# A change to a kernel

A Trainium2 kernel in Tile. Each change is traced through the code before it is run; then its result is given, and at the end why.

## The inputs

From the reference program:

~~~python
D_MODEL = 1024
BATCH = 1
SEQ = 2048
DEPTH = 1
DEC_BATCH = 8
DEC_SEQ = 1
PAST_LEN = 2048
PAGE_SIZE = 128
N_META = 16
BLOCK = 128
HEAD_DIM = 64
SSD_WIDTH = 3 * D_MODEL // 8
SSD_HEADS = SSD_WIDTH // HEAD_DIM
SSD_GROUPS = 2
SSD_STATE = 128
SSD_CONV = 4
SSD_XBC = SSD_WIDTH + 2 * SSD_GROUPS * SSD_STATE
SB_WIDTH = 3 * D_MODEL // 8
SB_HEADS = SB_WIDTH // HEAD_DIM
SB_BIAS_INIT = -6.0
RG_WIDTH = D_MODEL // 4
RG_BLOCKS = 4
RG_BLOCK_DIM = RG_WIDTH // RG_BLOCKS
RG_CONV = 4
RG_C = 8.0
MIX_WIDTH = SSD_WIDTH + SB_WIDTH + RG_WIDTH
IN_COLS = 2 * SSD_WIDTH + 2 * SSD_GROUPS * SSD_STATE + SSD_HEADS + 3 * SB_WIDTH + 2 * RG_WIDTH
D_FF = 2816
FFN_CONV = 3
EPS = 1e-6
kernel_name = 'hymba_ssd_stickbreak_rglru_convffn_step'
_first_inputs = setup_inputs
_narrow_inputs = setup_inputs
~~~

The reference program's inputs, by name, type and shape:

~~~text
x_prompt: float32 [1, 2048, 1024]
x_sample: float32 [8, 1, 1024]
cache_k: float32 [1, 160, 128, 6, 64]
cache_v: float32 [1, 160, 128, 6, 64]
page_table: int32 [8, 16]
state_ssm: float32 [1, 8, 6, 64, 128]
state_ssm_conv: float32 [1, 8, 3, 896]
state_rg: float32 [1, 8, 256]
state_rg_conv: float32 [1, 8, 3, 256]
state_ffn_conv: float32 [1, 8, 2, 2816]
meta_tokens: float32 [16, 1024]
norm1: float32 [1, 1024]
w_in: float32 [1, 1024, 2950]
ssd_conv_w: float32 [1, 4, 896]
ssd_conv_b: float32 [1, 896]
ssd_dt_bias: float32 [1, 6]
ssd_a_log: float32 [1, 6]
ssd_d: float32 [1, 6]
ssd_norm: float32 [1, 384]
q_norm: float32 [1, 64]
k_norm: float32 [1, 64]
sb_bias: float32 [1, 6]
sb_out_norm: float32 [1, 384]
rg_conv_w: float32 [1, 4, 256]
rg_conv_b: float32 [1, 256]
rg_wa: float32 [1, 4, 64, 64]
rg_ba: float32 [1, 4, 64]
rg_wx: float32 [1, 4, 64, 64]
rg_bx: float32 [1, 4, 64]
rg_lambda: float32 [1, 256]
rg_out_norm: float32 [1, 256]
w_out: float32 [1, 1024, 1024]
norm2: float32 [1, 1024]
w_up: float32 [1, 1024, 5632]
ffn_conv_w: float32 [1, 3, 2816]
ffn_conv_b: float32 [1, 2816]
w_down: float32 [1, 2816, 1024]
~~~

## The kernel

This version passes the check below. Parts that the changes do not touch are left out, as marked.

~~~python
from contextlib import ExitStack
import concourse.bass as bass
import concourse.tile as tile
from concourse import mybir
from concourse.bass import ds
from concourse.masks import make_identity
F32 = mybir.dt.float32
F32R = mybir.dt.float32r
I32 = mybir.dt.int32
BF16 = mybir.dt.bfloat16
AF = mybir.ActivationFunctionType
ALU = mybir.AluOpType
AX = mybir.AxisListType
PSUM = bass.MemoryType.PSUM
DRAM = bass.MemoryType.DRAM
D = 1024
NK = 8
T = 2064
NMETA = 16
NQ = 4
CH = 512
TAIL = 16
SOFF = 32
SMALL = 40
WL = CH + SMALL
SCOL = CH + SOFF
NB = 8
H = 6
HD = 64
FF = 2816
NF = 22
EPS = 1e-6
NPAGE = 16
C_ERF = 0.044715
C_TANH = 0.7978845608028654
def build(tc, a, o):
    nc = tc.nc
    ctx = ExitStack()
    with ctx:
        cp = ctx.enter_context(tc.tile_pool(name="cp", bufs=1))
        wp = ctx.enter_context(tc.tile_pool(name="wp", bufs=1))
        tp = ctx.enter_context(tc.tile_pool(name="tp", bufs=1))
        pm = ctx.enter_context(tc.tile_pool(name="pm", bufs=1, space=PSUM))
        dp = ctx.enter_context(tc.tile_pool(name="dp", bufs=1, space=DRAM))
        cnt = [0]
        def mk(pool, shape, dt, tag, bufs):
            cnt[0] += 1
            t = pool.tile(list(shape), dt, tag=tag, name=f"{tag}_{cnt[0]}", bufs=bufs)
            return t
        def const(shape, dt, tag):
            return mk(cp, shape, dt, tag, 1)
        NMM, NSD = 5, 3
        def psm():
            return mk(pm, [128, 512], F32, "mm", NMM)
        def pss():
            return mk(pm, [128, 512], F32, "sd", NSD)
        NT, NU, NB3 = 8, 17, 3
        def tmp(shape, dt=F32, tag="t", bufs=NT):
            return mk(tp, shape, dt, tag, bufs)
        def ut(dt=F32):
            return mk(tp, [128, 516], dt, "u", NU)
        def b3(shape, dt=F32):
            return mk(tp, shape, dt, "b3", NB3)
        ident = const([128, 128], F32, "ident")
        make_identity(nc, ident)
        ii = const([128, 64], F32, "ii")
# ... lines 67 to 70 left out
        nc.gpsimd.affine_select(out=umask, in_=umask, pattern=[[1, 128]], compare_op=ALU.is_ge,
                                fill=0.0, base=0, channel_multiplier=-1)
        zcol = const([128, 1], F32, "zcol")
        nc.vector.memset(zcol, 0.0)
        tiny = const([128, 1], F32, "tiny")
        nc.vector.memset(tiny, 1e-34)
        mhalf = const([128, 30], F32, "mhalf")
        nc.vector.memset(mhalf, -0.5)
        def bcast(src, n, tag):
            t = const([128, n], F32, tag)
            nc.sync.dma_start(t, bass.AP(tensor=src.tensor, offset=src.offset, ap=[[0, 128], [1, n]]))
            return t
        def direct(src, shape, tag):
            t = const(shape, F32, tag)
            nc.sync.dma_start(t, src)
            return t
        def gain(src):
            t = mk(cp, [128, D], F32, "gain", 1)
            nc.sync.dma_start(t, bass.AP(tensor=src.tensor, offset=src.offset, ap=[[0, 128], [1, D]]))
            return t
        def dram(shape, tag):
            return mk(dp, shape, F32, tag, 1)
        def rows(t):
            return 128 if t < 4 else SMALL
        kts = [dram([2, 128, 3, CH], f"kts{c}") for c in range(NQ)]
        vts = [dram([CH, H, 128], f"vts{c}") for c in range(NQ)]
        qts = [dram([2, 128, 3, CH], f"qts{c}") for c in range(NQ)]
        ktt = dram([2, 128, 3, TAIL], "ktt")
        vtt = dram([TAIL, H, 128], "vtt")
        qtt = dram([2, 128, 3, TAIL], "qtt")
        mixd = [dram([CH, D], f"mix{c}") for c in range(NQ)]
        mixs = dram([SMALL, D], "mixs")
        zds = [[dram([rows(t), 384], f"z{c}_{t}") for t in range(4 if c < 3 else 5)] for c in range(NQ)]
        ysd = [dram([CH, 384], f"ysd{c}") for c in range(NQ)]
        def ntok(c):
            return CH if c < 3 else WL
        def ntile(c):
            return 4 if c < 3 else 5
        def cols(t):
            return t * 128, t * 128 + rows(t)
        def pieces(c):
            return [(0, CH)] if c < 3 else [(0, WL // 2), (WL // 2, WL // 2)]
        def wpart(src, shape):
            n = 1
            for s in shape[1:]:
                n *= s
            st = mk(wp, [128, 1024], F32, "ws", 2)
            hi = mk(wp, [128, 1024], F32R, "wh", 3)
            lo = mk(wp, [128, 1024], F32R, "wl", 3)
            nc.sync.dma_start(st[:, :n], src)
            nc.scalar.copy(hi[:, :n], st[:, :n])
            nc.vector.tensor_tensor(lo[:, :n], st[:, :n], hi[:, :n].bitcast(F32), ALU.subtract)
            if len(shape) == 3:
                return (hi[:, :n].rearrange("p (k c) -> p k c", k=shape[1]),
                        lo[:, :n].rearrange("p (k c) -> p k c", k=shape[1]))
            return hi[:, :n], lo[:, :n]
        def rstd(ss, n, count, tag="rs"):
            r = ss.shape[0]
            v = tmp([128, 30], F32, "rv", 4)
            nc.vector.tensor_scalar(v[:r, :n], ss, 1.0 / count, EPS, ALU.mult, ALU.add)
            w = tmp([128, 30], F32, "rw", 4)
            nc.gpsimd.tensor_tensor(w[:r, :n], v[:r, :n], mhalf[:r, :n], ALU.pow)
            return w[:r, :n]
        def to_hx(xn, r, hx, col):
            for half in range(2):
                pt = psm()
                pv = pt.rearrange("p (k t) -> p k t", k=4)
                for k in range(4):
                    kk = half * 4 + k
                    nc.tensor.transpose(pv[:, k, :r], xn[:r, kk * 128:(kk + 1) * 128], ident[:r, :r])
                hi = hx[0][:, half * 4:half * 4 + 4, col:col + r]
                lo = hx[1][:, half * 4:half * 4 + 4, col:col + r]
                nc.scalar.copy(hi, pv[:, :, :r])
                nc.vector.tensor_tensor(lo, pv[:, :, :r], hi.bitcast(F32), ALU.subtract)
        def new_hx():
            return (mk(cp, [128, NK, WL], F32R, "hxh", 1), mk(cp, [128, NK, WL], F32R, "hxl", 1))
        def rms_rows(x, r, n):
            sq = tmp([128, D], BF16)
            ss = tmp([128, 1], F32, "ss", 4)
            nc.scalar.activation(sq[:r, :n], x, AF.Square, accum_out=ss[:r])
            rs = rstd(ss[:r], 1, n)
            return rs
        def lin_T(parts_hl, hx, c):
            outs = []
            wh, wl = parts_hl
            for c0, n in pieces(c):
                p = psm()
                i = 0
                for k in range(NK):
                    for w_, h_ in ((wh, hx[0]), (wh, hx[1]), (wl, hx[0])):
                        nc.tensor.matmul(p[:, :n], w_[:, k, :], h_[:, k, c0:c0 + n],
                                         start=(i == 0), stop=(i == 3 * NK - 1))
                        i += 1
                outs.append((p, c0, n))
            return outs
        def lin_N(srcs, n, hx, c):
            ps = [psm() for _ in range(ntile(c))]
            for q, src in enumerate(srcs):
                wh, wl = wpart(src, [128, 2, n])
                for t in range(ntile(c)):
                    t0, t1 = cols(t)
                    r = rows(t)
                    for k in range(2):
                        kk = 2 * q + k
                        for j, (h_, w_) in enumerate(((hx[0], wh), (hx[0], wl), (hx[1], wh))):
                            nc.tensor.matmul(ps[t][:r, :n], h_[:, kk, t0:t1], w_[:, k, :],
                                             start=(kk == 0 and j == 0), stop=(kk == NK - 1 and j == 2))
                yield 6 * ntile(c) * n / 2.4e3
            lin_N.out = ps
# ... lines 180 to 195 left out
        cw = direct(a["ssd_conv"], [128, 7, 5], "cw")
# ... lines 197 to 227 left out
        def softplus_into(out, x, r, n, sign=1.0):
            l = log1p_exp_neg_abs(x, r, n)
            m = tmp([128, 32], F32, "sm", 12)
            nc.vector.tensor_scalar(m[:r, :n], x, sign, 0.0, ALU.mult, ALU.max)
            nc.vector.tensor_tensor(out, m[:r, :n], l[:r, :n], ALU.add)
# ... lines 233 to 237 left out
        hist = const([128, 7, 3], F32, "hist")
# ... lines 239 to 249 left out
        scv = direct(a["s_ssm_conv"], [128, 7, 3, 8], "scv")
# ... lines 251 to 253 left out
        nscv = const([128, 7, 3, 8], F32, "nscv")
# ... lines 255 to 260 left out
        def conv(outs, c, wts, j, hs, taps, samp, nsamp):
            W = ntok(c)
            nt = CH if c < 3 else CH + TAIL
            nh = taps - 1
            buf = tmp([128, WL + 3])
            acc = tmp([128, WL + 3])
            nc.vector.tensor_copy(buf[:, 0:nh], hs[:, j, :])
            for p, c0, n in outs:
                nc.scalar.copy(buf[:, nh + c0:nh + c0 + n], p[:, :n])
                nc.scalar.activation(acc[:, c0:c0 + n], p[:, :n], AF.Identity,
                                     bias=wts[:, j, taps:taps + 1], scale=wts[:, j, taps - 1:taps])
            for q in range(nh):
                nc.vector.scalar_tensor_tensor(acc[:, :nt], buf[:, q:q + nt], wts[:, j, q:q + 1], acc[:, :nt],
                                               ALU.mult, ALU.add)
            nc.vector.tensor_copy(hs[:, j, :], buf[:, nt:nt + nh])
            if c == 3:
                for q in range(nh):
                    nc.vector.scalar_tensor_tensor(acc[:, SCOL:SCOL + 8], samp[:, j, q, :], wts[:, j, q:q + 1],
                                                   acc[:, SCOL:SCOL + 8], ALU.mult, ALU.add)
                nc.vector.tensor_copy(nsamp[:, j, nh - 1, :], buf[:, nh + SCOL:nh + SCOL + 8])
            return acc
        st = {}
        def x_src(c, t):
            if t == 4:
                return a["xs40"]
            r0 = c * CH + t * 128
            return a["xp"][r0:r0 + 128, :]
        def inproj(c):
            W = ntok(c)
            nt = CH if c < 3 else CH + TAIL
            hx = new_hx()
            g1 = gain(a["norm1"])
            for t in range(ntile(c)):
                r = rows(t)
                x = mk(tp, [128, D], F32, "xst", 2)
                nc.sync.dma_start(x[:r], x_src(c, t))
                rs = rms_rows(x[:r], r, D)
                nc.vector.scalar_tensor_tensor(x[:r], x[:r], rs, g1[:r], ALU.mult, ALU.mult)
                to_hx(x, r, hx, t * 128)
                yield 1.0
            xbc = mk(cp, [128, 7, WL], F32, "xbc", 1)
            st[c, "xbc"] = xbc
            for j in range(7):
                w = wpart(a["w_inT"][j], [128, NK, 128])
                outs = lin_T(w, hx, c)
                acc = conv(outs, c, cw, j, hist, 4, scv, nscv)
                s = tmp([128, WL + 3])
                nc.scalar.activation(s[:, :W], acc[:, :W], AF.Sigmoid)
                nc.vector.tensor_tensor(xbc[:, j, :W], acc[:, :W], s[:, :W], ALU.mult)
                yield 5.2
            if c == 3:
                nc.sync.dma_start(o["sconvs"], nscv)
                nc.sync.dma_start(o["nsconv"], hist)
            yield from lin_N([a["w_dtq"][q] for q in range(4)], 390, hx, c)
            ps = lin_N.out
            dtr = mk(cp, [128, 5, H], F32, "dtr", 1)
            st[c, "dtr"] = dtr
            if c == 3:
                nc.vector.memset(dtr[:, 4, :], 0.0)
            for t in range(ntile(c)):
                r = rows(t)
                nc.vector.tensor_tensor(dtr[:r, t, :], ps[t][:r, 0:6], dtb[:r], ALU.add)
                head_rms(ps[t][:r, 6:390], r, None)
                qn = head_rms.out
                store_T(qn, r, c, t, qts[c], qtt, gq)
            yield 1.0
            for nm in ("z", "k", "v"):
                yield from lin_N([a["w_" + nm][q] for q in range(4)], 384, hx, c)
                ps = lin_N.out
                if nm == "z":
# ... lines 331 to 337 left out
                elif nm == "k":
                    for t in range(ntile(c)):
# ... lines 340 to 343 left out
                        store_T(kn, r, c, t, kts[c], ktt, None)
                else:
                    for t in range(ntile(c)):
                        r = rows(t)
                        vn = tmp([128, WL + 3])
                        nc.scalar.copy(vn[:r, :384], ps[t][:r, :384])
                        out_rows(o["nv"], o["vs"], vn, c, t)
                        vh = b3([128, H, 128], F32R)
                        vv = vn[:r, :384].rearrange("p (h d) -> p h d", h=H)
                        nc.scalar.copy(vh[:r, :, 0:64], vv)
                        nc.vector.tensor_tensor(vh[:r, :, 64:128], vv, vh[:r, :, 0:64].bitcast(F32), ALU.subtract)
                        if t < 4:
                            nc.sync.dma_start(vts[c][t * 128:(t + 1) * 128], vh.bitcast(F32))
                        else:
                            nc.sync.dma_start(vtt, vh[:TAIL].bitcast(F32))
                yield 1.0
            yield from rglru(hx, c)
        def head_rms(p, r, g):
            sq = ut()
            nc.scalar.activation(sq[:r, :384], p, AF.Square)
            ss = tmp([128, 32], F32, "sm", 12)
            nc.vector.tensor_reduce(ss[:r, :H], sq[:r, :384].rearrange("p (h d) -> p h d", h=H), axis=AX.X, op=ALU.add)
            rs = rstd(ss[:r, :H], H, HD)
            n = ut()
            nv = n[:r, :384].rearrange("p (h d) -> p h d", h=H)
            nc.vector.tensor_tensor(nv, p.rearrange("p (h d) -> p h d", h=H),
                                    rs[:, :, None].to_broadcast([r, H, HD]), ALU.mult)
            if g is not None:
                nc.vector.tensor_tensor(nv, nv, g[:r, None, :].to_broadcast([r, H, HD]), ALU.mult)
            head_rms.out = n
        def store_T(n, r, c, t, dst, dstt, scale):
            p = pss()
            for b in range(3):
                nc.tensor.transpose(p[:, b * 128:b * 128 + r], n[:r, b * 128:(b + 1) * 128], ident[:r, :r])
            hi = ut(F32R)
            lo = ut(F32R)
# ... lines 380 to 391 left out
            else:
                for j, v in enumerate((hv, lv)):
                    nc.sync.dma_start(dstt[j], v[:, :, :TAIL].bitcast(F32))
                if scale is not None:
                    qs = const([128, 3, 8], F32, "qs")
                    nc.vector.tensor_scalar(qs, pv[:, :, SOFF:SOFF + 8], scale, None, ALU.mult)
                    st["qs"] = qs
        def out_rows(dst, dsts, src, c, t):
            if t < 4:
                r0 = c * CH + t * 128
# ... lines 402 to 405 left out
        def rglru(hx, c):
            W = ntok(c)
# ... lines 408 to 470 left out
        def mix_store(y, c, t, c0, n):
            if t < 4:
                nc.sync.dma_start(mixd[c][t * 128:(t + 1) * 128, c0:c0 + n], y)
            else:
                nc.sync.dma_start(mixs[0:TAIL, c0:c0 + n], y[0:TAIL])
                nc.sync.dma_start(mixs[SOFF:SMALL, c0:c0 + n], y[SOFF:SMALL])
        def ssd(c):
            W = ntok(c)
# ... lines 479 to 487 left out
            for t in range(nt_):
# ... lines 489 to 495 left out
                E = b3([128, 780])
# ... lines 497 to 584 left out
                yield 2.0
        def ssd_sample(y, xbc, dt, dta):
            sl = slice(SCOL, SCOL + 8)
            pick = ident[0:SMALL, SOFF:SMALL]
# ... lines 589 to 608 left out
                    def col(g, n):
                        return xbc[:, 3 + 2 * k + g, SCOL + s:SCOL + s + 1].to_broadcast([128, n])
# ... lines 611 to 636 left out
        def kload(c, b, j):
            k = ut(F32R)
            sc = kts[c]
            for q in range(2):
                nc.sync.dma_start(k[q * 64:(q + 1) * 64, :CH].bitcast(F32), sc[q, j * 64:(j + 1) * 64, b, :])
            return k
        def vload(c, h):
            v = ut(F32R)[:, :512].rearrange("p (t d) -> p t d", t=4)
            nc.sync.dma_start(v.bitcast(F32), vts[c][:, h, :].rearrange("(t p) d -> p t d", p=128))
            return v
        def stick(ps, rr, nk, bias, nbias, carry, mask):
            sz = ut()
            R = ut()
# ... lines 650 to 664 left out
            return sz, nxt[:rr]
        def attention(c):
            for h in range(H):
                b, j = h // 2, h % 2
                qA = ut(F32R)
                qB = ut(F32R)
                for q in range(2):
                    for hl, qt in ((0, qA), (1, qB)):
                        nc.sync.dma_start(qt[q * 64:(q + 1) * 64, :CH].bitcast(F32), qts[c][hl, j * 64:(j + 1) * 64, b, :])
                acc = mk(pm, [128, 512], F32, "sd", NSD)
                carry = [None] * 4
                for kc in range(c, -1, -1):
                    kT = kload(kc, b, j)
                    vT = vload(kc, h)
                    diag = kc == c
                    ws = []
                    for t in range(4):
                        nk = (t + 1) * 128 if diag else CH
                        p = pss()
                        nc.tensor.matmul(p[:, :nk], qA[:, t * 128:(t + 1) * 128], kT[:, :nk], start=True, stop=False)
                        nc.tensor.matmul(p[:, :nk], qB[:, t * 128:(t + 1) * 128], kT[:, :nk], start=False, stop=True)
                        def mask(sz, sm, nk=nk):
                            d = slice(nk - 128, nk)
                            nc.gpsimd.affine_select(out=sz[:, d], in_=sz[:, d], pattern=[[-1, 128]],
                                                    compare_op=ALU.is_gt, fill=0.0, base=0, channel_multiplier=1)
                            nc.gpsimd.affine_select(out=sm[:, d], in_=sm[:, d], pattern=[[-1, 128]],
                                                    compare_op=ALU.is_gt, fill=1.0, base=0, channel_multiplier=1)
                        w, R = stick(p, 128, nk, sbb[:, h:h + 1], sbn[:, h:h + 1], carry[t], mask if diag else None)
                        carry[t] = R
                        ws.append(w)
                        yield 0.5
                    for kb in range(4):
                        q0 = kb if diag else 0
                        p = pss()
                        for t in range(q0, 4):
                            nc.tensor.transpose(p[:, t * 128:(t + 1) * 128], ws[t][:, kb * 128:(kb + 1) * 128], ident)
                        wh = ut(F32R)
                        wl = ut(F32R)
                        s = slice(q0 * 128, CH)
                        nc.scalar.copy(wh[:, s], p[:, s])
                        nc.vector.tensor_tensor(wl[:, s], p[:, s], wh[:, s].bitcast(F32), ALU.subtract)
                        first = diag and kb == 0
                        last = kc == 0 and kb == 3
                        nc.tensor.matmul(acc[:, s], vT[:, kb, :], wh[:, s], start=first, stop=False, skip_group_check=True)
                        nc.tensor.matmul(acc[:, s], vT[:, kb, :], wl[:, s], start=False, stop=last, skip_group_check=True)
                        yield 0.9
                os_ = ut()
                nc.scalar.copy(os_[:, :CH], acc)
                po = pss()
                for t in range(4):
                    nc.tensor.matmul(po[:, t * 64:(t + 1) * 64], os_[:, t * 128:(t + 1) * 128], ii, start=True, stop=True)
                on = ut()
                nc.scalar.copy(on[:, :256], po[:, :256])
                nc.sync.dma_start(ysd[c][:, h * 64:(h + 1) * 64].rearrange("(t p) d -> p t d", p=128),
                                  on[:, :256].rearrange("p (t d) -> p t d", t=4))
                yield 0.5
            for t in range(4):
                yt = ut()
                nc.sync.dma_start(yt[:, :384], ysd[c][t * 128:(t + 1) * 128, :])
                sb_norm(yt[:, :384], 128, c, t)
            yield 0.5
        def sb_norm(y, r, c, t):
            rs = rms_rows(y, r, 384)
            nc.vector.scalar_tensor_tensor(y, y, rs, gsb[:r], ALU.mult, ALU.mult)
            mix_store(y, c, t, 384, 384)
        def attention_tail():
            ysm = const([128, 384], F32, "ysm")
            nc.vector.memset(ysm, 0.0)
            qp = []
            for hl in range(2):
                q_ = b3([128, H * H * TAIL], F32R)
                nc.vector.tensor_copy(q_, zcol.to_broadcast([128, H * H * TAIL]))
                for h in range(H):
                    b, j = h // 2, h % 2
                    for q in range(2):
                        o0 = h * 96 + h * TAIL
                        nc.sync.dma_start(q_[q * 64:(q + 1) * 64, o0:o0 + TAIL].bitcast(F32), qtt[hl, j * 64:(j + 1) * 64, b, :])
                qp.append(q_)
            b96 = direct(a["b96"], [96, 1], "b96")
            nb96 = const([96, 1], F32, "nb96")
            nc.vector.tensor_scalar(nb96, b96, -1.0, None, ALU.mult)
            m96 = direct(a["m96"], [96, TAIL], "m96")
            im96 = const([96, TAIL], F32, "im96")
            nc.vector.tensor_scalar(im96, m96, -1.0, 1.0, ALU.mult, ALU.add)
            acc = pss()
            carry = None
            R_ = 96
            for kc in range(NQ, -1, -1):
                nk = CH if kc < NQ else TAIL
                p = pss()
                for h in range(H):
                    b, j = h // 2, h % 2
                    if kc < NQ:
                        kT = kload(kc, b, j)
                    else:
                        kT = ut(F32R)
                        for q in range(2):
                            nc.sync.dma_start(kT[q * 64:(q + 1) * 64, :TAIL].bitcast(F32), ktt[q, j * 64:(j + 1) * 64, b, :])
                    for hl in range(2):
                        nc.tensor.matmul(p[:R_, :nk], qp[hl][:, h * 96:(h + 1) * 96], kT[:, :nk],
                                         start=(h == 0 and hl == 0), stop=(h == H - 1 and hl == 1))
                def mask(sz, sm):
                    nc.vector.tensor_tensor(sz[:R_, :TAIL], sz[:R_, :TAIL], m96, ALU.mult)
                    nc.vector.tensor_tensor(sm[:R_, :TAIL], sm[:R_, :TAIL], im96, ALU.max)
                w, R = stick(p, R_, nk, b96, nb96, carry, mask if kc == NQ else None)
                carry = R
                nb = max(1, nk // 128)
                bk = min(nk, 128)
                pt = pss()
                for kb in range(nb):
                    nc.tensor.transpose(pt[:bk, kb * 96:(kb + 1) * 96], w[:R_, kb * bk:(kb + 1) * bk], ident[:R_, :R_])
                wh = ut(F32R)
                wl = ut(F32R)
                nc.scalar.copy(wh[:bk, :nb * 96], pt[:bk, :nb * 96])
                nc.vector.tensor_tensor(wl[:bk, :nb * 96], pt[:bk, :nb * 96], wh[:bk, :nb * 96].bitcast(F32), ALU.subtract)
                for h in range(H):
                    if kc < NQ:
                        vT = vload(kc, h)
                    else:
                        vT = ut(F32R)[:, :512].rearrange("p (t d) -> p t d", t=4)
                        nc.sync.dma_start(vT[:TAIL, 0, :].bitcast(F32), vtt[:, h, :])
                    for kb in range(nb):
                        for i, x in enumerate((wh, wl)):
                            nc.tensor.matmul(acc[:, h * TAIL:(h + 1) * TAIL], vT[:bk, kb, :],
                                             x[:bk, kb * 96 + h * TAIL:kb * 96 + (h + 1) * TAIL],
                                             start=(kc == NQ and h == 0 and i == 0), stop=(kc == 0 and kb == nb - 1 and i == 1),
                                             skip_group_check=True)
                yield 3.0
            os_ = ut()
            nc.scalar.copy(os_[:, :96], acc[:, :96])
            po = pss()
            for h in range(H):
                nc.tensor.matmul(po[:TAIL, h * 64:(h + 1) * 64], os_[:, h * TAIL:(h + 1) * TAIL], ii, start=True, stop=True)
            nc.scalar.copy(ysm[:TAIL], po[:TAIL, :384])
            yield 0.5
            qs = st["qs"]
            q2 = tmp([128, 3, 8, 2], F32, "q2", 1)
            nc.vector.memset(q2, 0.0)
            for j in range(2):
                nc.vector.tensor_copy(q2[j * 64:(j + 1) * 64, :, :, j], qs[j * 64:(j + 1) * 64])
            pti = const([1, 8 * NPAGE], I32, "pti")
            nc.sync.dma_start(pti, a["page_table"].rearrange("b n -> (b n)")[None, :])
            sall = b3([128, NPAGE, 48])
            issued = []
            def page_load(dst, src, i):
                with ExitStack() as es:
                    if len(issued) >= 4:
                        es.enter_context(tc.issue_after(issued[-4].ins))
                    v = nc.sync.value_load(pti[0:1, i:i + 1], min_val=0, max_val=a["n_pool"] - 1)
                issued.append(nc.sync.dma_start(dst, src[ds(v, 1)].rearrange("o p b k -> p (o b) k")))
            for s in range(8):
                p = pss()
                for n in range(NPAGE):
                    kp = ut()[:, :384].rearrange("p (b k) -> p b k", b=3)
                    page_load(kp, a["ckT"], s * NPAGE + n)
                    for b in range(3):
                        nc.tensor.matmul(p[:, n * 6 + 2 * b:n * 6 + 2 * b + 2], kp[:, b, :], q2[:, b, s, :], start=True, stop=True)
                    if n % 4 == 3:
                        yield 0.5
                nc.vector.tensor_copy(sall[:, :, s * 6:(s + 1) * 6], p[:, :96].rearrange("p (n h) -> p n h", h=6))
            b48 = direct(a["b48"], [48, 1], "b48")
            nb48 = const([48, 1], F32, "nb48")
            nc.vector.tensor_scalar(nb48, b48, -1.0, None, ALU.mult)
            wS = b3([128, NPAGE, 48])
            carry = None
            for kc in range(3, -1, -1):
                p = pss()
                for n in range(4):
                    nc.tensor.transpose(p[:48, n * 128:(n + 1) * 128], sall[:, kc * 4 + n, :], ident)
                w, R = stick(p, 48, CH, b48, nb48, carry, None)
                carry = R
                pt = pss()
                for n in range(4):
                    nc.tensor.transpose(pt[:, n * 48:(n + 1) * 48], w[:48, n * 128:(n + 1) * 128], ident[:48, :48])
                nc.scalar.copy(wS[:, kc * 4:kc * 4 + 4, :], pt[:, :192].rearrange("p (n s) -> p n s", n=4))
                yield 1.0
            ysT = tmp([128, 3, SMALL], F32, "ysT", 1)
            nc.vector.memset(ysT, 0.0)
            for s in range(8):
                po = pss()
                for n in range(NPAGE):
                    vp = ut()[:, :384].rearrange("p (b k) -> p b k", b=3)
                    page_load(vp, a["cv"], s * NPAGE + n)
                    for b in range(3):
                        nc.tensor.matmul(po[:, b * 2:b * 2 + 2], vp[:, b, :], wS[:, n, s * 6 + 2 * b:s * 6 + 2 * b + 2],
                                         start=(n == 0 and b == 0), stop=(n == NPAGE - 1), skip_group_check=True)
                    if n % 4 == 3:
                        yield 0.5
                pv = po[:, :6].rearrange("p (b j) -> p b j", j=2)
                for j in range(2):
                    nc.vector.tensor_copy(ysT[j * 64:(j + 1) * 64, :, SOFF + s], pv[j * 64:(j + 1) * 64, :, j])
            p = pss()
            for b in range(3):
                nc.tensor.transpose(p[:SMALL, b * 128:(b + 1) * 128], ysT[:, b, :], ident)
            nc.vector.tensor_copy(ysm[SOFF:SMALL], p[SOFF:SMALL, :384])
            sb_norm(ysm[:SMALL], SMALL, 3, 4)
            yield 0.5
        def outproj(c):
            hx = new_hx()
            xs = []
            for t in range(ntile(c)):
                r = rows(t)
                m = mk(tp, [128, D], F32, "xst", 2)
                if t < 4:
                    nc.sync.dma_start(m, mixd[c][t * 128:(t + 1) * 128, :])
                else:
                    nc.gpsimd.memset(m, 0.0)
                    nc.sync.dma_start(m[0:TAIL], mixs[0:TAIL])
                    nc.sync.dma_start(m[SOFF:SMALL], mixs[SOFF:SMALL])
                to_hx(m, r, hx, t * 128)
                x2 = mk(cp, [128, D], F32, f"x2_{t}", 1)
                nc.sync.dma_start(x2[:r], x_src(c, t))
                xs.append(x2)
                yield 1.0
            for half in range(2):
                yield from lin_N([a["w_out"][half, q] for q in range(4)], 512, hx, c)
                ps = lin_N.out
                for t in range(ntile(c)):
                    r = rows(t)
                    s = slice(half * 512, half * 512 + 512)
                    nc.vector.tensor_tensor(xs[t][:r, s], xs[t][:r, s], ps[t][:r], ALU.add)
                yield 1.0
            hx = new_hx()
            g2 = gain(a["norm2"])
            for t in range(ntile(c)):
                r = rows(t)
                rs = rms_rows(xs[t][:r], r, D)
                xn = mk(tp, [128, D], F32, "xst", 2)
                nc.vector.scalar_tensor_tensor(xn[:r], xs[t][:r], rs, g2[:r], ALU.mult, ALU.mult)
                to_hx(xn, r, hx, t * 128)
                yield 1.0
            st[c, "x2"] = xs
            st[c, "h2"] = hx
        def ffn(c):
            W = ntok(c)
            hx, xs = st[c, "h2"], st[c, "x2"]
            def up(f):
                wg = wpart(a["w_up"][0, f], [128, NK, 128])
                og = lin_T(wg, hx, c)
                g = conv(og, c, fw, f, fhist, 3, sfv, nsfv)
                s = tmp([128, WL + 3])
                nc.scalar.activation(s[:, :W], g[:, :W], AF.Sigmoid)
                nc.vector.tensor_tensor(g[:, :W], g[:, :W], s[:, :W], ALU.mult)
                yield 5.2
                wu = wpart(a["w_up"][1, f], [128, NK, 128])
                ou = lin_T(wu, hx, c)
                hi = mk(tp, [128, WL], F32R, "ah", 2)
# ... lines 912 to 947 left out
            for t in range(ntile(c)):
                if t < 4:
                    r0 = c * CH + t * 128
                    skip = NMETA if (c == 0 and t == 0) else 0
                    nc.sync.dma_start(o["y"][r0 + skip - NMETA:r0 + 128 - NMETA, :], xs[t][skip:128])
                else:
                    nc.sync.dma_start(o["y"][T - TAIL - NMETA:T - NMETA, :], xs[t][0:TAIL])
                    nc.sync.dma_start(o["ysam"], xs[t][SOFF:SMALL])
            if c == 3:
                nc.sync.dma_start(o["nffn"], fhist)
                nc.sync.dma_start(o["ffns"], nsfv)
            yield 1.0
        def run(*gens):
            for g in gens:
                for _ in g:
                    pass
        def chain(*gens):
            for g in gens:
                yield from g
        def mingle(main, side, ratio):
            m = s = 0.0
            alive = True
            for u in main:
                m += u
                while alive and s < m * ratio:
                    try:
                        s += next(side)
                    except StopIteration:
                        alive = False
            for _ in side:
                pass
        def side(c):
            yield from ssd(c)
            yield from attention(c)
            if c == 3:
                yield from attention_tail()
        def side_units(c):
            n = 1 + 4 * 4
            n += H * ((c + 1) * (2.0 + 3.6) + 0.5)
            if c == 3:
                n += 80
            return n
        FFN_U = 22 * 10.4 + 11 * 4 * 5.2
        INP_U = 4 + 7 * 5.2 + 4 * 4 * 4 + 25
        run(inproj(0))
        mingle(inproj(1), side(0), side_units(0) / INP_U * 1.1)
        run(outproj(0))
        for c in range(1, NQ):
            last = c == NQ - 1
            main = ffn(c - 1) if last else chain(ffn(c - 1), inproj(c + 1))
            mu = FFN_U + (0 if last else INP_U)
            mingle(main, side(c), side_units(c) / mu * 1.05)
            run(outproj(c))
        run(ffn(NQ - 1))
        if cnt[0] < 0:
            raise RuntimeError
_INS = {
    "xp": (T, D), "xs40": (SMALL, D), "norm1": (1, D), "norm2": (1, D), "ssd_norm": (1, 384), "sb_out_norm": (1, 384),
    "rg_out_norm": (1, 256), "q_norm": (1, HD), "k_norm": (1, HD), "ssd_dt_bias": (1, H), "ssd_a_log": (1, H), "ssd_d": (1, H),
    "sb_bias": (1, H), "ssd_conv": (128, 7, 5), "rg_conv": (128, 2, 5), "ffn_conv": (128, NF, 4), "rg_lambda": (128, 2),
    "rg_ba": (128, 2), "rg_bx": (128, 2), "rg_wa": (4, 64, 64), "rg_wx": (4, 64, 64), "s_ssm_conv": (128, 7, 3, 8),
    "s_rg_conv": (128, 2, 3, 8), "s_ffn_conv": (128, NF, 2, 8), "s_rg": (128, 2, 8), "s_ssm": (128, 8, 3, 128),
    "w_inT": (11, 128, NK, 128), "w_dtq": (4, 128, 2, 390), "w_z": (4, 128, 2, 384), "w_k": (4, 128, 2, 384),
    "w_v": (4, 128, 2, 384), "w_out": (2, 4, 128, 2, 512), "w_up": (2, NF, 128, NK, 128), "w_down": (NF, 128, D),
    "b96": (96, 1), "b48": (48, 1), "m96": (96, TAIL),
}
_FLAT = ("w_inT", "w_dtq", "w_z", "w_k", "w_v", "w_out", "w_up")
_OUTS = {
    "y": (2048, D), "ysam": (8, D), "nk": (T, 384), "nv": (T, 384), "nssm": (128, 384), "nsconv": (128, 7, 3), "nrg": (128, 2),
    "nrgconv": (128, 2, 3), "nffn": (128, NF, 2), "ks": (8, 384), "vs": (8, 384), "ssms": (128, 8, 3, 128),
    "sconvs": (128, 7, 3, 8), "rgs": (128, 2, 8), "rgconvs": (128, 2, 3, 8), "ffns": (128, NF, 2, 8),
}
def layout(inp):
# ... lines 1021 to 1025 left out
    small = np.zeros((SMALL, D), f["x_prompt"].dtype)
# ... lines 1027 to 1029 left out
    for n in ("norm1", "norm2", "ssd_norm", "sb_out_norm", "rg_out_norm", "q_norm", "k_norm", "ssd_dt_bias", "ssd_a_log",
              "ssd_d", "sb_bias"):
        c[n] = f[n]
    def taps(wt, b, nb):
        return np.concatenate([wt[0], b], 0).reshape(-1, nb, 128).transpose(2, 1, 0)
    c["ssd_conv"] = taps(f["ssd_conv_w"], f["ssd_conv_b"], 7)
# ... lines 1036 to 1039 left out
    c["rg_wa"], c["rg_wx"] = f["rg_wa"][0], f["rg_wx"][0]
    def chans(s, nb):
        return s.reshape(8, -1, nb, 128).transpose(3, 2, 1, 0)
    c["s_ssm_conv"] = chans(f["state_ssm_conv"][0], 7)
    c["s_rg_conv"] = chans(f["state_rg_conv"][0], 2)
    c["s_ffn_conv"] = chans(f["state_ffn_conv"][0], NF)
    c["s_rg"] = f["state_rg"][0].reshape(8, 2, 128).transpose(2, 1, 0)
    c["s_ssm"] = f["state_ssm"][0].reshape(8, 3, 128, 128).transpose(2, 0, 1, 3)
    cut = [384 + 128 * j for j in range(7)] + [2438, 2566, 2694, 2822]
    c["w_inT"] = np.stack([w[:, :, s:s + 128].transpose(1, 0, 2) for s in cut])
    def seg(s, n):
        return w[:, :, s:s + n].reshape(4, 2, 128, n).transpose(0, 2, 1, 3)
    c["w_dtq"], c["w_z"], c["w_k"], c["w_v"] = seg(1280, 390), seg(0, 384), seg(1670, 384), seg(2054, 384)
    c["w_out"] = f["w_out"][0].reshape(4, 2, 128, 2, 512).transpose(3, 0, 2, 1, 4)
    c["w_up"] = f["w_up"][0].reshape(NK, 128, 2, NF, 128).transpose(2, 3, 1, 0, 4)
    c["w_down"] = f["w_down"][0].reshape(NF, 128, D)
    bias = f["sb_bias"][0]
    c["b96"] = np.repeat(bias, TAIL)[:, None]
    c["b48"] = np.tile(bias, 8)[:, None]
    i = np.arange(TAIL)
    c["m96"] = np.tile((i[None, :] < i[:, None]), (H, 1)).astype(np.float32)
    ck = f["cache_k"][0]
    c["ckT"] = ck.reshape(-1, 128, 3, 128).transpose(0, 3, 2, 1)
    c["cv"] = f["cache_v"][0].reshape(-1, 128, 3, 128)
    c["page_table"] = f["page_table"]
    return {k: np.ascontiguousarray(v) for k, v in c.items()}
def unlay(r):
    import numpy as np
    def chans(s):
        return np.ascontiguousarray(s.transpose(3, 2, 1, 0).reshape(1, 8, s.shape[2], -1))
    def prompt(s):
        return np.ascontiguousarray(s.transpose(2, 1, 0).reshape(1, 1, s.shape[2], -1))
    return (
        r["y"].reshape(1, 2048, D), r["ysam"].reshape(8, 1, D), r["nk"].reshape(1, 1, T, H, HD), r["nv"].reshape(1, 1, T, H, HD),
        np.ascontiguousarray(r["nssm"].T).reshape(1, 1, H, HD, 128), prompt(r["nsconv"]),
        np.ascontiguousarray(r["nrg"].T).reshape(1, 1, 256), prompt(r["nrgconv"]), prompt(r["nffn"]),
        r["ks"].reshape(1, 8, 1, H, HD), r["vs"].reshape(1, 8, 1, H, HD),
        np.ascontiguousarray(r["ssms"].transpose(1, 2, 0, 3)).reshape(1, 8, H, HD, 128), chans(r["sconvs"]),
        np.ascontiguousarray(r["rgs"].transpose(2, 1, 0)).reshape(1, 8, 256), chans(r["rgconvs"]), chans(r["ffns"]),
    )
def program(nc, arrays):
    a, o = {}, {}
    for n, x in arrays.items():
        ap = nc.dram_tensor("in_" + n, x.shape, mybir.dt.from_np(x.dtype), kind="ExternalInput").ap()
        a[n] = ap
    for n, s in _OUTS.items():
        o[n] = nc.dram_tensor("out_" + n, s, F32, kind="ExternalOutput").ap()
    a["n_pool"] = arrays["cv"].shape[0]
    for n in _FLAT:
        v = a[n]
        lead = len(v.shape) - 3
        names = "abc"[:lead]
        a[n] = v.rearrange(" ".join(names) + " p k c -> " + " ".join(names) + " p (k c)")
    with tile.TileContext(nc) as tc:
        build(tc, a, o)
# ... lines 1095 to 1103 left out
~~~

## The check

Each version is built for the chip and then run in the instruction-level simulator with its race detector on. The run must end, and the outputs must be finite and agree with the reference within bounds. A version can fail by a data race, a semaphore race, a deadlock, NaN or inf, wrong values, a read of memory that it has not written, or a refusal by the build. The simulator fills memory that was never written with NaN and refuses most reads of bytes that still belong to an earlier tile. Tile gives a tile its slot at its first write; tiles of one tag take their slots in the order in which the code first writes them, while other ready work may be reordered; a deadlock over slots is found when the kernel is built.

## Change 1, to the kernel above

~~~diff
--- before.py
+++ after.py
@@ -298,19 +298,6 @@
                 nc.vector.scalar_tensor_tensor(x[:r], x[:r], rs, g1[:r], ALU.mult, ALU.mult)
                 to_hx(x, r, hx, t * 128)
                 yield 1.0
-            xbc = mk(cp, [128, 7, WL], F32, "xbc", 1)
-            st[c, "xbc"] = xbc
-            for j in range(7):
-                w = wpart(a["w_inT"][j], [128, NK, 128])
-                outs = lin_T(w, hx, c)
-                acc = conv(outs, c, cw, j, hist, 4, scv, nscv)
-                s = tmp([128, WL + 3])
-                nc.scalar.activation(s[:, :W], acc[:, :W], AF.Sigmoid)
-                nc.vector.tensor_tensor(xbc[:, j, :W], acc[:, :W], s[:, :W], ALU.mult)
-                yield 5.2
-            if c == 3:
-                nc.sync.dma_start(o["sconvs"], nscv)
-                nc.sync.dma_start(o["nsconv"], hist)
             yield from lin_N([a["w_dtq"][q] for q in range(4)], 390, hx, c)
             ps = lin_N.out
             dtr = mk(cp, [128, 5, H], F32, "dtr", 1)
@@ -358,6 +345,19 @@
                             nc.sync.dma_start(vtt, vh[:TAIL].bitcast(F32))
                 yield 1.0
             yield from rglru(hx, c)
+            xbc = mk(cp, [128, 7, WL], F32, "xbc", 1)
+            st[c, "xbc"] = xbc
+            for j in range(7):
+                w = wpart(a["w_inT"][j], [128, NK, 128])
+                outs = lin_T(w, hx, c)
+                acc = conv(outs, c, cw, j, hist, 4, scv, nscv)
+                s = tmp([128, WL + 3])
+                nc.scalar.activation(s[:, :W], acc[:, :W], AF.Sigmoid)
+                nc.vector.tensor_tensor(xbc[:, j, :W], acc[:, :W], s[:, :W], ALU.mult)
+                yield 5.2
+            if c == 3:
+                nc.sync.dma_start(o["sconvs"], nscv)
+                nc.sync.dma_start(o["nsconv"], hist)
         def head_rms(p, r, g):
             sq = ut()
             nc.scalar.activation(sq[:r, :384], p, AF.Square)
@@ -728,8 +728,7 @@
             nc.vector.scalar_tensor_tensor(y, y, rs, gsb[:r], ALU.mult, ALU.mult)
             mix_store(y, c, t, 384, 384)
         def attention_tail():
-            ysm = const([128, 384], F32, "ysm")
-            nc.vector.memset(ysm, 0.0)
+            ysm = st["ysm"]
             qp = []
             for hl in range(2):
                 q_ = b3([128, H * H * TAIL], F32R)
@@ -746,7 +745,7 @@
             m96 = direct(a["m96"], [96, TAIL], "m96")
             im96 = const([96, TAIL], F32, "im96")
             nc.vector.tensor_scalar(im96, m96, -1.0, 1.0, ALU.mult, ALU.add)
-            acc = pss()
+            acc = [pss(), pss()]
             carry = None
             R_ = 96
             for kc in range(NQ, -1, -1):
@@ -777,31 +776,27 @@
                 wl = ut(F32R)
                 nc.scalar.copy(wh[:bk, :nb * 96], pt[:bk, :nb * 96])
                 nc.vector.tensor_tensor(wl[:bk, :nb * 96], pt[:bk, :nb * 96], wh[:bk, :nb * 96].bitcast(F32), ALU.subtract)
-                for h in range(H):
-                    if kc < NQ:
-                        vT = vload(kc, h)
-                    else:
-                        vT = ut(F32R)[:, :512].rearrange("p (t d) -> p t d", t=4)
-                        nc.sync.dma_start(vT[:TAIL, 0, :].bitcast(F32), vtt[:, h, :])
-                    for kb in range(nb):
+                for kb in range(nb):
+                    vT = b3([128, 768], F32R)
+                    src = vts[kc][kb * 128:(kb + 1) * 128] if kc < NQ else vtt
+                    nc.sync.dma_start(vT[:bk].bitcast(F32), src.rearrange("p h d -> p (h d)"))
+                    for hf in range(2):
                         for i, x in enumerate((wh, wl)):
-                            nc.tensor.matmul(acc[:, h * TAIL:(h + 1) * TAIL], vT[:bk, kb, :],
-                                             x[:bk, kb * 96 + h * TAIL:kb * 96 + (h + 1) * TAIL],
-                                             start=(kc == NQ and h == 0 and i == 0), stop=(kc == 0 and kb == nb - 1 and i == 1),
-                                             skip_group_check=True)
+                            nc.tensor.matmul(acc[hf][:R_, :384], x[:bk, kb * 96:(kb + 1) * 96], vT[:bk, hf * 384:(hf + 1) * 384],
+                                             start=(kc == NQ and i == 0), stop=(kc == 0 and kb == nb - 1 and i == 1))
                 yield 3.0
-            os_ = ut()
-            nc.scalar.copy(os_[:, :96], acc[:, :96])
-            po = pss()
+            on = ut()
+            for hf in range(2):
+                full = ut()
+                nc.scalar.copy(full[:R_, :384], acc[hf][:R_, :384])
+                fv = full[:R_, :384].rearrange("p (h x d) -> p h x d", h=3, x=2)
+                nc.vector.tensor_tensor(on[:R_, hf * 192:(hf + 1) * 192].rearrange("p (h d) -> p h d", h=3),
+                                        fv[:, :, 0, :], fv[:, :, 1, :], ALU.add)
             for h in range(H):
-                nc.tensor.matmul(po[:TAIL, h * 64:(h + 1) * 64], os_[:, h * TAIL:(h + 1) * TAIL], ii, start=True, stop=True)
-            nc.scalar.copy(ysm[:TAIL], po[:TAIL, :384])
+                nc.sync.dma_start(ysm[:TAIL, h * 64:(h + 1) * 64], on[h * TAIL:(h + 1) * TAIL, h * 64:(h + 1) * 64])
             yield 0.5
+        def attention_sample():
             qs = st["qs"]
-            q2 = tmp([128, 3, 8, 2], F32, "q2", 1)
-            nc.vector.memset(q2, 0.0)
-            for j in range(2):
-                nc.vector.tensor_copy(q2[j * 64:(j + 1) * 64, :, :, j], qs[j * 64:(j + 1) * 64])
             pti = const([1, 8 * NPAGE], I32, "pti")
             nc.sync.dma_start(pti, a["page_table"].rearrange("b n -> (b n)")[None, :])
             sall = b3([128, NPAGE, 48])
@@ -811,17 +806,21 @@
                     if len(issued) >= 4:
                         es.enter_context(tc.issue_after(issued[-4].ins))
                     v = nc.sync.value_load(pti[0:1, i:i + 1], min_val=0, max_val=a["n_pool"] - 1)
-                issued.append(nc.sync.dma_start(dst, src[ds(v, 1)].rearrange("o p b k -> p (o b) k")))
+                issued.append(nc.sync.dma_start(dst, src[ds(v, 1)].rearrange("o p d -> p (o d)")))
             for s in range(8):
                 p = pss()
+                for b in range(3):
+                    nc.tensor.matmul(p[:, b * 128:(b + 1) * 128], qs[:, b, s:s + 1].to_broadcast([128, 128]), ident,
+                                     start=True, stop=True)
+                qb = ut()
+                nc.scalar.copy(qb[:, :384], p[:, :384])
                 for n in range(NPAGE):
-                    kp = ut()[:, :384].rearrange("p (b k) -> p b k", b=3)
-                    page_load(kp, a["ckT"], s * NPAGE + n)
-                    for b in range(3):
-                        nc.tensor.matmul(p[:, n * 6 + 2 * b:n * 6 + 2 * b + 2], kp[:, b, :], q2[:, b, s, :], start=True, stop=True)
-                    if n % 4 == 3:
-                        yield 0.5
-                nc.vector.tensor_copy(sall[:, :, s * 6:(s + 1) * 6], p[:, :96].rearrange("p (n h) -> p n h", h=6))
+                    kp = ut()[:, :384]
+                    page_load(kp, a["ck"], s * NPAGE + n)
+                    nc.vector.tensor_tensor(kp, kp, qb[:, :384], ALU.mult)
+                    nc.vector.tensor_reduce(sall[:, n, s * 6:(s + 1) * 6], kp.rearrange("p (h d) -> p h d", h=H),
+                                            axis=AX.X, op=ALU.add)
+                    yield 0.25
             b48 = direct(a["b48"], [48, 1], "b48")
             nb48 = const([48, 1], F32, "nb48")
             nc.vector.tensor_scalar(nb48, b48, -1.0, None, ALU.mult)
@@ -838,26 +837,31 @@
                     nc.tensor.transpose(pt[:, n * 48:(n + 1) * 48], w[:48, n * 128:(n + 1) * 128], ident[:48, :48])
                 nc.scalar.copy(wS[:, kc * 4:kc * 4 + 4, :], pt[:, :192].rearrange("p (n s) -> p n s", n=4))
                 yield 1.0
-            ysT = tmp([128, 3, SMALL], F32, "ysT", 1)
-            nc.vector.memset(ysT, 0.0)
+            pick = ut()[:, :8 * SMALL].rearrange("p (s r) -> p s r", s=8)
+            nc.vector.memset(pick, 0.0)
             for s in range(8):
-                po = pss()
+                nc.vector.memset(pick[:, s, SOFF + s:SOFF + s + 1], 1.0)
+            tot = ut()[:SMALL, :384]
+            for s in range(8):
+                acc = ut()[:, :384]
                 for n in range(NPAGE):
-                    vp = ut()[:, :384].rearrange("p (b k) -> p b k", b=3)
+                    vp = ut()[:, :384]
                     page_load(vp, a["cv"], s * NPAGE + n)
-                    for b in range(3):
-                        nc.tensor.matmul(po[:, b * 2:b * 2 + 2], vp[:, b, :], wS[:, n, s * 6 + 2 * b:s * 6 + 2 * b + 2],
-                                         start=(n == 0 and b == 0), stop=(n == NPAGE - 1), skip_group_check=True)
-                    if n % 4 == 3:
-                        yield 0.5
-                pv = po[:, :6].rearrange("p (b j) -> p b j", j=2)
-                for j in range(2):
-                    nc.vector.tensor_copy(ysT[j * 64:(j + 1) * 64, :, SOFF + s], pv[j * 64:(j + 1) * 64, :, j])
-            p = pss()
-            for b in range(3):
-                nc.tensor.transpose(p[:SMALL, b * 128:(b + 1) * 128], ysT[:, b, :], ident)
-            nc.vector.tensor_copy(ysm[SOFF:SMALL], p[SOFF:SMALL, :384])
-            sb_norm(ysm[:SMALL], SMALL, 3, 4)
+                    for h in range(H):
+                        hs = slice(h * 64, (h + 1) * 64)
+                        wc = wS[:, n, s * 6 + h:s * 6 + h + 1]
+                        if n == 0:
+                            nc.vector.tensor_scalar(acc[:, hs], vp[:, hs], wc, None, ALU.mult)
+                        else:
+                            nc.vector.scalar_tensor_tensor(acc[:, hs], vp[:, hs], wc, acc[:, hs], ALU.mult, ALU.add)
+                    yield 0.25
+                p = pss()
+                nc.tensor.matmul(p[:SMALL, :384], pick[:, s, :], acc, start=True, stop=True)
+                if s == 0:
+                    nc.vector.tensor_copy(tot, p[:SMALL, :384])
+                else:
+                    nc.vector.tensor_tensor(tot, tot, p[:SMALL, :384], ALU.add)
+            nc.vector.tensor_copy(st["ysm"][SOFF:SMALL], tot[SOFF:SMALL])
             yield 0.5
         def outproj(c):
             hx = new_hx()
@@ -964,41 +968,46 @@
         def chain(*gens):
             for g in gens:
                 yield from g
-        def mingle(main, side, ratio):
-            m = s = 0.0
-            alive = True
-            for u in main:
+        def mingle(*streams):
+            live = [[g, 0.0, n] for g, n in streams]
+            while live:
+                x = min(live, key=lambda e: e[1] / e[2])
+                try:
+                    x[1] += next(x[0])
+                except StopIteration:
+                    live.remove(x)
+        def take(g, n):
+            m = 0.0
+            while m < n:
+                u = next(g)
                 m += u
-                while alive and s < m * ratio:
-                    try:
-                        s += next(side)
-                    except StopIteration:
-                        alive = False
-            for _ in side:
-                pass
+                yield u
         def side(c):
             yield from ssd(c)
             yield from attention(c)
-            if c == 3:
-                yield from attention_tail()
         def side_units(c):
-            n = 1 + 4 * 4
-            n += H * ((c + 1) * (2.0 + 3.6) + 0.5)
-            if c == 3:
-                n += 80
-            return n
+            return 17 + H * ((c + 1) * (2.0 + 3.6) + 0.5)
+        def small():
+            ysm = const([128, 384], F32, "ysm")
+            nc.vector.memset(ysm, 0.0)
+            st["ysm"] = ysm
         FFN_U = 22 * 10.4 + 11 * 4 * 5.2
-        INP_U = 4 + 7 * 5.2 + 4 * 4 * 4 + 25
+        INP_U = 4 + 11 * 5.2 + 4 * 4 * 4 + 4
+        OUT_U = 70
         run(inproj(0))
-        mingle(inproj(1), side(0), side_units(0) / INP_U * 1.1)
-        run(outproj(0))
-        for c in range(1, NQ):
-            last = c == NQ - 1
-            main = ffn(c - 1) if last else chain(ffn(c - 1), inproj(c + 1))
-            mu = FFN_U + (0 if last else INP_U)
-            mingle(main, side(c), side_units(c) / mu * 1.05)
-            run(outproj(c))
-        run(ffn(NQ - 1))
+        mingle((inproj(1), INP_U), (side(0), side_units(0)))
+        mingle((inproj(2), INP_U), (side(1), side_units(1)))
+        mingle((inproj(3), INP_U), (ssd(2), 17))
+        small()
+        rest = [chain(outproj(0), ffn(0)), chain(outproj(1), ffn(1)), chain(outproj(2), ffn(2))]
+        smp = attention_sample()
+        mingle((rest[0], OUT_U + FFN_U), (chain(attention(2), ssd(3)), side_units(2) * 1.05), (take(smp, 22), 22))
+        mingle((chain(rest[1], rest[2]), 2 * (OUT_U + FFN_U)),
+               (chain(attention(3), attention_tail()), (side_units(3) + 16) * 1.05),
+               (smp, 50))
+        sb_norm(st["ysm"][:SMALL], SMALL, 3, 4)
+        run(outproj(3))
+        run(ffn(3))
         if cnt[0] < 0:
             raise RuntimeError
 _INS = {
@@ -1059,8 +1068,8 @@
     i = np.arange(TAIL)
     c["m96"] = np.tile((i[None, :] < i[:, None]), (H, 1)).astype(np.float32)
     ck = f["cache_k"][0]
-    c["ckT"] = ck.reshape(-1, 128, 3, 128).transpose(0, 3, 2, 1)
-    c["cv"] = f["cache_v"][0].reshape(-1, 128, 3, 128)
+    c["ck"] = ck.reshape(-1, 128, 384)
+    c["cv"] = f["cache_v"][0].reshape(-1, 128, 384)
     c["page_table"] = f["page_table"]
     return {k: np.ascontiguousarray(v) for k, v in c.items()}
 def unlay(r):
~~~

### Trace

1. The hunks in order.
- `inproj`: the `xbc` block (tag "xbc", 1 slot; "mm", "t", "ws"/"wh"/"wl") moves after `rglru`.
- `attention_tail`: `ysm` comes from `st["ysm"]`.
- `acc = [pss(), pss()]`: two tiles of PSUM tag "sd" instead of one.
- The V loop: `vT` is a "b3" tile [128, 768]; matmuls write `acc[hf][:96, :384]`.
- The epilogue: `on` and `full` from "u", six SBUF-to-SBUF DMAs into `ysm`.
- New generator `attention_sample`: `q2` is removed; `qb`, `kp`, `pick`, `tot`, `acc`, `vp` come from "u"; `sall` and `wS` stay on "b3".
- `mingle` takes several streams; new `take` and `small`; new order of stages.
- `layout`: `ckT` becomes `ck` [pool, 128, 384]; `cv` has the same shape.

2. Does tag "sd" have room for the new `acc`? The passing code has `NMM, NSD = 5, 3` and `pss()` returns `mk(pm, [128, 512], F32, "sd", NSD)`. Each tile is 512 × 4 B = 2 KiB per partition, one bank; 5 + 3 = 8 banks, which matches the 8 banks per partition in the Trainium skill, "PSUM — Partial Sum Buffer". So "sd" has three slots and the diff does not change that. Tile gives a slot at the first write, and releases it after the last access.

3. Trip kc = 4 (`nk = TAIL = 16`, `nb = 1`, `bk = 16`).
- `p` is first written by `matmul(p[:R_, :nk], ...)` and takes one slot. `stick` reads it.
- `pt` is first written by `transpose(pt[:bk, 0:96], w[:96, 0:16], ...)`. `w` is a "u" tile that `stick` returns.
- `acc[0]` is first written by the matmul with hf = 0, i = 0, and `acc[1]` by hf = 1, i = 0. Both are read only after the loop, by `nc.scalar.copy(full[:R_, :384], acc[hf][:R_, :384])`.
- With `p` and `pt` released, the two `acc` tiles fit. From here two of three slots are held until kc = 0 ends.

4. Trip kc = 3 (`nk = 512`, `nb = 4`), the tail taken alone. One slot is free. `p` takes it. `pt` then needs a slot, which comes only when `p` is released. The body of `stick` is left out, so its reads of `p` are not traced; it returns `sz`, a "u" tile, and the transposes read only `w`. If every read of `p` ends inside `stick`, `p` and `pt` alternate in the one free slot, and trips 2, 1, 0 repeat that. Alone, the tail's PSUM use can just be met, provided no other stream holds an "sd" tile over a yield.

5. Does another stream hold "sd" across yields in the last `mingle`? In `attention_sample` the first `p` is consumed at once by `nc.scalar.copy(qb[:, :384], p[:, :384])`; the `p`/`pt` of the kc loop are consumed before `yield 1.0`; the last `p` is written and read with no yield between. The printed `ffn` and `outproj` lines use `psm()`; part of `ffn` is left out. `attention(3)` ends before the tail starts, by `chain`. The printed lines show no PSUM cycle here.

6. Tag "b3": `NB3 = 3`. The tail allocates `q_ = b3([128, H * H * TAIL], F32R)` twice, hl = 0 and 1. Both are read by `matmul(p[:R_, :nk], qp[hl][:, h * 96:(h + 1) * 96], ...)` in every trip, down to kc = 0. They hold two slots for the whole loop. The new `vT = b3([128, 768], F32R)` needs the third from kc = 4 on. Alone it rotates in one slot. Is that slot free?

7. `attention_sample` holds "b3" tiles too. `sall` is first written by the first `tensor_reduce` and last read at kc = 0 by `transpose(p[:48, ...], sall[:, kc * 4 + n, :], ident)`. `wS` is first written at kc = 3 and read until the last page of s = 7. Its units: 8 × 16 × 0.25 = 32, then 4 × 1.0, then 32, then 0.5, total 68.5. `take(smp, 22)` uses 22, leaving 46.5 against a weight of 50.
- The attention stream has weight (`side_units(3)` + 16) × 1.05; `side_units(3)` = 17 + 6 × (4 × 5.6 + 0.5) = 154.4, so 178.92.
- `attention(3)` yields 6 × (4 × (2.0 + 3.6) + 0.5) + 0.5 = 137.9 units. The tail therefore starts at fraction 137.9 / 178.92 = 0.77.
- At 0.77 `smp` has spent about 38.5 units: 10 finish the scores, 4 the kc loop, 24.5 of the V phase, that is s = 6. `sall` is released; `wS` is live, with reads still to be written up to fraction 46.5 / 50 = 0.93.
- So at tail trip kc = 4 the three slots hold `wS`, `qp[0]`, `qp[1]`, and the first `vT` must wait for `wS`. That wait is a cycle only if the remaining reads of `wS` depend on something behind `vT`.

8. Follow those reads. They are `scalar_tensor_tensor(acc[:, hs], vp[:, hs], wc, ...)`, or `tensor_scalar` at n = 0, each page needing a new `vp = ut()`, first written in code order within tag "u". The tail's trips are written at fractions 0.77, 0.79, 0.80, 0.82, 0.84, between these pages.
- Trip kc = 4: `wh`, `wl` are read by matmuls that need `vT`, so they stay held.
- Trip kc = 3: `p`, `stick`, `pt`, `wh`, `wl` could proceed if TensorE matmuls are reordered past the blocked ones; each trip holds two more "u" slots, ten in all, beside `pick`, `tot`, `acc`.
- With that reordering, `qp` is released after the score matmuls of kc = 0, and 13 of `NU = 17` leaves room. This place alone proves no cycle; it depends on the scheduler and on `stick`.

9. Tag "u" in the scores phase: `qb` lives over 16 `kp` tiles while other streams allocate; `pick` and `tot` live over 128 `vp` tiles. Slots come from a free pool, so a long life costs one slot each.

10. Tag "b3" in the fourth `mingle`: `sall` holds one slot; `ssd(3)` allocates `E = b3([128, 780])` and the rest of its lines are left out. Two slots remain; whether they suffice is not shown.

11. Single-slot tags under the new order. Tag "dtr", `mk(cp, [128, 5, H], F32, "dtr", 1)`: with `xbc` moved, `inproj(c+1)` writes `dtr` after about 4 + 4 × 3.9 = 19.6 units of 129.2, fraction 0.15 (each `lin_N` yield is 6 × 4 × 390 / 2400 = 3.9).
- In `mingle((inproj(3), INP_U), (ssd(2), 17))`, `ssd(2)` is spread over the whole range at weight 17. The new `dtr` is written from `ps[t]`, five "mm" tiles at c = 3 (yields of 4.875, fraction 0.19), which is all of `NMM`.
- `dtr` of chunk 3 waits for the last read of `dtr` of chunk 2. All five "mm" slots wait on `tensor_tensor(dtr[:r, t, :], ps[t][:r, 0:6], ...)`. The reads of `dtr` in `ssd` are left out; whether they come early is not shown. `hx` of chunk 2 is released before, so that tag closes.

12. Values and operands.
- `qb[p, b*128+m] = qs[m, b, s]` through `ident`, matching `ck` columns h × 64 + d. `qs` is written in `store_T` at c = 3, t = 4, before `attention_sample`.
- Tail: `acc[hf]` has `start` at kc = 4, i = 0 in separate banks; `fv` adds the hi and lo halves; `on[h*16:(h+1)*16, h*64:...]` is the diagonal block.
- `tot` sums 128 partitions into row 32 + s; `ysm` is zeroed in `small()` before use. `tot[32:40]` starts at partition 32. Both SBUF inputs of the new vector instructions start at partition 0.

13. Weighing. The arithmetic closes, and Tile orders all accesses. The pressure is on slots: at the tail `wS`, `qp[0]`, `qp[1]` fill "b3" when `vT` is wanted, while "sd" and "u" are near their counts. If the score matmuls of trips 3 to 0 run ahead, `wh`/`wl` pile up; any "u", "sd" or engine-order wait behind the blocked matmuls closes the cycle with the reads of `wS`. Step 11 offers an earlier possible cycle. None is proved on every schedule, but a slot deadlock found at build is the likeliest first failure.

Verdict before the run: it deadlocks (chance of passing: 30 in 100).

### Result

The version deadlocked.

~~~text
DeadlockException: Deadlock detected!
Tile b3_5484_25954 (needed by I-25955, InstDMACopy from kernel.py::782) is waiting for a slot of tag 'b3' of pool 'tp' (bufs=3); all of that tag's slots are held by b3_4154_18735, b3_5463_25868, b3_5464_25882.
Tile ws_5832_28187 (needed by I-28190, InstDMACopy from kernel.py::120) is waiting for a slot of tag 'ws' of pool 'wp' (bufs=2); all of that tag's slots are held by ws_5821_28105, ws_5829_28151.
Tile wh_5822_28106 (needed by I-28109, InstTensorCopy from kernel.py::121) is waiting for a slot of tag 'wh' of pool 'wp' (bufs=3); all of that tag's slots are held by wh_5813_27998, wh_5816_28034, wh_5819_28070.
If the tiles on a line above must be live at the same time, raise bufs= for their tag or give some of them another tag.
  line 1109, in kernel: program(nc, arrays)
  line 1102, in program: with tile.TileContext(nc) as tc:
~~~

## Trying a fix

The first line is about `b3_5484`, the `vT` DMA. By creation order the holders are `wS` (`b3_4154`) and the two `q_` tiles (5463, 5464), the slot count that step 7 reached. Step 8 left the cycle open; first-write order closes it. `acc[0]` needs `vT`, so trip kc = 3's `p`, later in tag "sd", cannot be written; `stick`'s `sz`, likely written from `p`, then holds up every later "u" tile, including the `vp` pages whose products are the last reads of `wS`. The "ws" and "wh" lines fit `outproj(3)`, which waits behind. Moving `vT` from "u" to "b3" set this off. A repair can free `vT` from `wS`. A half row, 384 floats, fits a "u" tile of 516; a fourth "b3" slot would cost about 3 KiB per partition.

~~~diff
--- before.py
+++ after.py
@@ -778,10 +778,11 @@
                 nc.vector.tensor_tensor(wl[:bk, :nb * 96], pt[:bk, :nb * 96], wh[:bk, :nb * 96].bitcast(F32), ALU.subtract)
                 for kb in range(nb):
-                    vT = b3([128, 768], F32R)
-                    src = vts[kc][kb * 128:(kb + 1) * 128] if kc < NQ else vtt
-                    nc.sync.dma_start(vT[:bk].bitcast(F32), src.rearrange("p h d -> p (h d)"))
                     for hf in range(2):
+                        hh = slice(hf * 3, (hf + 1) * 3)
+                        vT = ut(F32R)
+                        src = vts[kc][kb * 128:(kb + 1) * 128, hh, :] if kc < NQ else vtt[:, hh, :]
+                        nc.sync.dma_start(vT[:bk, :384].bitcast(F32), src.rearrange("p h d -> p (h d)"))
                         for i, x in enumerate((wh, wl)):
-                            nc.tensor.matmul(acc[hf][:R_, :384], x[:bk, kb * 96:(kb + 1) * 96], vT[:bk, hf * 384:(hf + 1) * 384],
+                            nc.tensor.matmul(acc[hf][:R_, :384], x[:bk, kb * 96:(kb + 1) * 96], vT[:bk, :384],
                                              start=(kc == NQ and i == 0), stop=(kc == 0 and kb == nb - 1 and i == 1))
                 yield 3.0
~~~

In the tail "b3" then holds `wS` and two `q_` tiles, exactly three. Each `vT` in "u" dies after two matmuls, so in code order one more slot is live beside `wh`, `wl`, `pick`, `tot` and the sample's `acc`, likely well under 17. "sd" still needs two `acc` tiles plus one passing tile, which fits if `stick` ends its reads of `p`. The main risk is a value fault or race that the deadlock hid. Chance of passing: 83 in 100.

The patched version passed the check.

The pass confirms that freeing `vT` from "b3" cures the slot cycle; it was not run on a chip. The tail's V loads rise from 17 loads of full rows to 34 loads of half rows, so the single full-row load per block is given up, while both `acc` tiles and the interleaving stay. "`sz`, likely written from `p`" was a guess at left-out lines; the run does not test it, and the printed `wh`, copied from `pt`, gives the same link. "b3" has no spare slot there.

## Why change 1 failed

The deciding rule is stated in the check: tiles of one tag are first written in code order. It carries a wait for a slot from one tag into another, so a stalled first write holds up every later tile of its tag, whichever stream made it.

Before the change, `vload` put V in "u", and `sall` and `wS` came in the code after the last read of `qp`, so these lines could not close a cycle.

On a chip. The build stops while the instructions are being ordered, so no program exists and nothing reaches a chip.

The trace in hindsight. Step 7 decided it by counting `wS`, `qp[0]` and `qp[1]` against the waiting `vT`.
- Step 7, "46.5 / 50 = 0.93": the reads of `wS` end at 10 + 4 + 32 = 46 units, fraction 0.92.
- Step 8, "could proceed if TensorE matmuls are reordered" and "proves no cycle": false. `p` of kc = 3 follows `acc[0]` in "sd" write order, and `acc[0]` needs `vT`.
- Step 9, `tot` living "over 128 `vp` tiles": `tot` is first written after the sixteen pages of s = 0, so it lives over 112.
- Step 13, "None is proved on every schedule": false for the same reason as step 8.

Steps 4, 10 and 11 rested on left-out lines. The patched version keeps both `acc` tiles, the `dtr` order, and `sall` on "b3" beside `ssd(3)`, and it passed, so those places hold no deadlock.

To carry over. When generators are newly interleaved or a tile moves to a small tag, count the tiles of that tag that can be live at the same time, over all streams. For a tile that must wait, follow the first-write order of every other tag behind its readers to see whether a holder can still be released.
